# A change to a kernel

A Trainium2 kernel in Tile. Each change is traced through the code before it is run; then its result is given, and at the end why.

## The inputs

From the reference program:

~~~python
D_MODEL = 1024
BATCH = 1
SEQ = 512
DEPTH = 1
N_HEADS = 4
HEAD_DIM = D_MODEL // 8
MIX_W = N_HEADS * HEAD_DIM
N_BRANCH = 3
CHUNK = 64
GLA_RANK = 16
GLA_TAU = 16
CONV_K = 4
D_FF = 4 * D_MODEL
EPS = 1e-6
kernel_name = 'hybrid_mlstm_gla_gdn_block'
_first_inputs = setup_inputs
_narrow_inputs = setup_inputs
~~~

The reference program's inputs, by name, type and shape:

~~~text
x: float32 [1, 512, 1024]
w_in: float32 [1, 1024, 9248]
b_if: float32 [1, 8]
w_gla_lr: float32 [1, 16, 512]
b_gla: float32 [1, 512]
conv_gdn: float32 [1, 4, 1536]
a_log: float32 [1, 4]
dt_bias: float32 [1, 4]
g_norm_mix: float32 [1, 1024]
g_norm_mlp: float32 [1, 1024]
g_head_mlstm: float32 [1, 512]
g_head_gla: float32 [1, 512]
g_head_gdn: float32 [1, 512]
w_up: float32 [1, 3, 512, 1024]
w_out: float32 [1, 1024, 1024]
w_mlp_in: float32 [1, 1024, 4096]
w_mlp_out: float32 [1, 4096, 1024]
g_final: float32 [1024]
~~~

## The kernel

This version passes the check below. Parts that the changes do not touch are left out, as marked.

~~~python
from contextlib import ExitStack
import concourse.bass as bass
import concourse.tile as tile
from concourse import mybir
from concourse._compat import with_exitstack
F32 = mybir.dt.float32
F32R = mybir.dt.float32r
I32 = mybir.dt.int32
U32 = mybir.dt.uint32
AF = mybir.ActivationFunctionType
ALU = mybir.AluOpType
P = 128
D = 1024
S = 512
H = 4
NC = 4
MW = 512
# ... lines 18 to 24 stand in the diff
T_DK, T_DV, T_DQ, T_MQ, T_MK, T_LQ, T_LK, T_GATE = 0, 2, 4, 6, 8, 10, 12, 14
G_DZ, G_MV, G_MO, G_LV, G_LR = 0, 1, 2, 3, 4
@with_exitstack
# ... lines 28 to 34 stand in the diff
    mp = ctx.enter_context(tc.tile_pool(name="mp", bufs=4, space=bass.MemoryType.PSUM))
    def slot(name, dt=F32, n=S):
        t = sp.tile([P, SLOTN], dt, name=name, tag="s")
        return t[:, :n]
    def gps(name):
        return gp.tile([P, 512], F32, name=name, tag="g")
    def mps(name):
        return mp.tile([P, 512], F32, name=name, tag="m")
    def small(name, n, dt=F32, bufs=4):
        return tp.tile([P, n], dt, name=name, tag=f"t{n}", bufs=bufs)
    def h4(t):
        return t.rearrange("p (a b) -> p a b", a=4)
    def bc(col, n=P):
        return col.unsqueeze(2).broadcast_to([col.shape[0], col.shape[1], n])
    def rsqrt(o, v, n):
        i = small("rs_i", n, I32)
        t = small("rs_t", n)
        y = i.bitcast(F32)
        nc.vector.tensor_single_scalar(i, v.bitcast(I32), 1, op=ALU.logical_shift_right)
        nc.vector.tensor_scalar(i, i, -1.0, float(0x5F3759DF), op0=ALU.mult, op1=ALU.add)
        for k in range(3):
            nc.vector.tensor_mul(t, y, y)
            nc.vector.scalar_tensor_tensor(t, t, -0.5, v, op0=ALU.mult, op1=ALU.mult)
            nc.vector.scalar_tensor_tensor(o if k == 2 else y, t, 1.5, y, op0=ALU.add, op1=ALU.mult)
    cs = cp.tile([P, C_SRST], F32, name="cs")
    pr = cp.tile([P, P_N], F32, name="pr")
    nc.scalar.dma_start(pr, prm)
    nc.scalar.dma_start(cs[:, :C_LV], cst[:, :C_LV])
    ident = cs[:, C_ID:C_ID + P]
    ones = cp.tile([P, 1], F32, name="ones")
    nc.gpsimd.memset(ones, 1.0)
    xh = cp.tile([P, 8, S], F32R, name="uh", tag="uh")
    xl = cp.tile([P, 8, S], F32R, name="ul", tag="ul")
    def norm_tile(src, r, gcol, dh, dl, t, nm):
        for hf in range(2):
# ... lines 70 to 83 left out
    def row_rstd(halves, nm):
        ss = small(nm + "ss", 2)
        for hf in range(2):
            sq = slot(nm + "sq")
            nc.scalar.activation(sq, halves[hf], AF.Square, accum_out=ss[:, hf:hf + 1])
        v = small(nm + "v", 1)
        nc.vector.tensor_add(v, ss[:, 0:1], ss[:, 1:2])
        nc.vector.tensor_scalar(v, v, 1.0 / D, EPS, op0=ALU.mult, op1=ALU.add)
        r = small(nm + "r", 1)
        rsqrt(r, v, 1)
        return r
    for t in range(4):
        xs = [slot(f"x{t}{hf}") for hf in range(2)]
        for hf in range(2):
            nc.sync.dma_start(xs[hf], x[t * P:(t + 1) * P, hf * 512:(hf + 1) * 512])
# ... lines 99 to 105 stand in the diff
        return t
    def split_w(r, name):
        a, b = r.shape[1], r.shape[2]
        h_ = wp.tile([P, a, b], F32R, name=name + "h", tag="wh")
        l_ = wp.tile([P, a, b], F32R, name=name + "l", tag="wl")
        nc.scalar.copy(h_, r)
        nc.vector.tensor_sub(l_, r, h_.bitcast(F32))
        return h_, l_
    def mm3(ps, ah, al, bh, bl, first, last):
        nc.tensor.matmul(ps, al, bh, start=first, stop=False)
        nc.tensor.matmul(ps, ah, bl, start=False, stop=False)
        nc.tensor.matmul(ps, ah, bh, start=False, stop=last)
    def proj_cm(idx, name, evac):
        r = raw_tile(w_cm[idx], name + "r")
        for j in range(2):
            wh, wl = split_w(r[:, :, j * P:(j + 1) * P], f"{name}{j}")
            ps = gps(f"{name}p{j}")
            for k in range(8):
                mm3(ps, wh[:, k], wl[:, k], xh[:, k], xl[:, k], k == 0, k == 7)
            evac(j, ps)
    def proj_tm(g, name, evac):
        pss = [gps(f"{name}p{t}") for t in range(4)]
        for half in range(2):
            r = raw_tile(w_tm[g, half], f"{name}r{half}")
            for q in range(2):
                wh, wl = split_w(r[:, 2 * q:2 * q + 2], f"{name}{half}{q}")
                for t in range(4):
                    for kk in range(2):
                        k = half * 4 + q * 2 + kk
                        tt = slice(t * P, (t + 1) * P)
                        mm3(pss[t], xh[:, k, tt], xl[:, k, tt], wh[:, kk], wl[:, kk], k == 0, k == 7)
        for t in range(4):
            evac(t, pss[t])
    def silu_to(dst, ps, name):
# ... lines 140 to 147 stand in the diff
    rsc = tp.tile([P, 8, 32], F32, name="rsc", bufs=1)
    nc.sync.dma_start(rsc, w_sc)
    wsh = wp.tile([P, 8, P], F32R, name="wsh", tag="wh")
    wsl = wp.tile([P, 8, P], F32R, name="wsl", tag="wl")
    nc.gpsimd.memset(wsh.bitcast(F32), 0.0)
    nc.gpsimd.memset(wsl.bitcast(F32), 0.0)
    for d0, s0, n in ((0, 0, 20), (32, 20, 4), (64, 24, 4), (96, 28, 4)):
# ... lines 155 to 180 stand in the diff
    sgn = cs[:, C_SGN:C_SGN + 1]
    nc.vector.tensor_scalar(y, rows, pr[:, P_BIAS:P_BIAS + 1], sgn, op0=ALU.add, op1=ALU.mult)
    def softplus_(yt, nm):
        e = slot(nm + "e")
        nc.scalar.activation(e, yt, AF.Abs)
        nc.scalar.activation(e, e, AF.Exp, scale=-1.0)
        ln = slot(nm + "ln")
        nc.scalar.activation(ln, e, AF.Ln, bias=1.0)
        w = slot(nm + "w")
        nc.vector.tensor_scalar(w, e, 1.0, -1.0, op0=ALU.add, op1=ALU.add)
        nc.gpsimd.tensor_sub(e, e, w)
        nc.gpsimd.tensor_add(ln, ln, e)
        nc.vector.scalar_tensor_tensor(yt, yt, 0.0, ln, op0=ALU.max, op1=ALU.add)
# ... lines 194 to 209 left out
    scr = nc.dram_tensor("scr_rows", (12, S), F32, kind="Internal").ap()
# ... lines 211 to 221 left out
    b_c, B_c, a_c, lb_c = (col[:, :, g] for g in range(4))
    cw = cp.tile([P, 8, 16], F32, name="cw")
    def c44(i):
        return cw[:, i].rearrange("p (c h) -> p c h", c=4)
    NB, BETA, NBE, ENM, EKT, RK, RQ = range(7)
    nc.vector.tensor_scalar_mul(c44(NB), b_c, -1.0)
    nc.scalar.activation(c44(BETA), lb_c, AF.Exp)
    t16 = small("t16", 16)
    t44 = t16.rearrange("p (c h) -> p c h", c=4)
    nc.vector.tensor_add(t44, lb_c, b_c)
    nc.scalar.activation(c44(NBE), t44, AF.Exp)
    nc.vector.tensor_scalar_mul(c44(NBE), c44(NBE), -1.0)
    t16 = small("t16", 16)
# ... lines 235 to 244 stand in the diff
    ebl = cp.tile([P, 16], F32, name="ebl")
    for h in range(4):
        e = [slot(f"em{h}{u}").rearrange("p (c a b) -> p c a b", c=2, a=2) for u in range(2)]
        q_ = slot(f"qe{h}")
        msk = cs[:, C_M0:C_M0 + 256].rearrange("p (o a b) -> p o a b", o=1, a=2).broadcast_to([P, 2, 2, P])
        for u in range(2):
            for i in range(2):
                nc.scalar.dma_start(e[u][:, :, i, :], scr[4 * i + h, 256 * u:256 * u + 256].rearrange("(c t) -> c t", c=2).partition_broadcast(P))
            nc.scalar.activation(h4(q_)[:, 2 * u:2 * u + 2], e[u][:, :, 0, :], AF.Exp)
# ... lines 254 to 262 left out
    kn = []
    for c in range(4):
        pk = mps(f"pk{c}")
        for h in range(4):
            nc.tensor.transpose(pk[:, h * P:(h + 1) * P], kc[h][:, c * P:(c + 1) * P], ident)
        for h in range(4):
            sq = small("sqk", P)
            nc.scalar.activation(sq, pk[:, h * P:(h + 1) * P], AF.Square, accum_out=ssk[:, c * 4 + h:c * 4 + h + 1])
        v4 = small("v4", 4)
# ... lines 272 to 276 left out
    knT = []
    for h in range(4):
        pk = mps(f"pkt{h}")
# ... lines 280 to 284 left out
    bv = []
# ... lines 286 to 293 left out
    for h in range(4):
        sq = slot("sqq")
# ... lines 296 to 302 left out
    for h in range(4):
        for c in range(4):
            nc.scalar.activation(em[h][c // 2][:, c % 2], em[h][c // 2][:, c % 2], AF.Exp, bias=cw[:, NB, c * 4 + h:c * 4 + h + 1])
        for cp2 in range(2):
            pg = mps(f"pg{h}{cp2}")
            for cc in range(2):
                c = cp2 * 2 + cc
                kk = knT[h][:, c * P:(c + 1) * P]
                nc.tensor.matmul(pg[:, cc * 256:cc * 256 + P], kk, qc[h][:, c * P:(c + 1) * P], start=True, stop=True)
                nc.tensor.matmul(pg[:, cc * 256 + P:cc * 256 + 256], kk, kk, start=True, stop=True)
            ev = em[h][cp2].rearrange("p c a b -> p (c a b)")
            nc.vector.tensor_mul(ev, ev, pg)
        nc.gpsimd.tensor_mul(qe[h], qe[h], qc[h])
    scu = nc.dram_tensor("scr_u", (4, 4, 4, 32, 32), F32, kind="Internal").ap()
    scx = nc.dram_tensor("scr_x", (4, 4, 4, 32, 32), F32, kind="Internal").ap()
    for h in range(4):
        for i in range(4):
# ... lines 320 to 327 stand in the diff
    tm = tp.tile([64, 256], F32, name="tmU", bufs=1)
    for s in range(31, 0, -1):
        n = 32 - s
# ... lines 331 to 338 stand in the diff
        nc.gpsimd.dma_start(xb[32 * i:32 * i + 32].rearrange("p (c h t) -> p c h t", c=4, h=4), scx[:, :, i].rearrange("c h s t -> s c h t"))
    xb4 = xb.rearrange("p (c h t) -> p c h t", c=4, h=4)
    xn = slot("xn")
    nc.vector.transpose(xn, xb)
    xn4 = xn.rearrange("p (c h t) -> p c h t", c=4, h=4)
    for h in range(4):
        for i in range(4):
            sl = slice(32 * i, 32 * i + 32)
            for u in range(2):
                nc.gpsimd.tensor_copy(em[h][u][sl, :, 1, sl], xb4[sl, 2 * u:2 * u + 2, h, :])
    pY = mps("pY")
    for c in range(4):
        for h in range(4):
            o = (c * 4 + h) * 32
            for i in (0, 2):
                lo, hi = slice(32 * i, 32 * i + 32), slice(32 * i + 32, 32 * i + 64)
                nc.tensor.matmul(pY[hi, o:o + 32], em[h][c // 2][lo, c % 2, 1, hi], xn4[lo, c, h, :], start=True, stop=True)
    Yt = slot("Yt")
    for i in (0, 2):
        hi = slice(32 * i + 32, 32 * i + 64)
        nc.vector.tensor_scalar_mul(Yt[hi], pY[hi], -1.0)
    pZ = mps("pZ")
    pT = mps("pT")
    for c in range(4):
        for h in range(4):
            o = (c * 4 + h) * 32
            for i in (0, 2):
# ... lines 366 to 376 stand in the diff
            for u in range(2):
                nc.scalar.copy(em[h][u][lo, :, 1, hi], pZ[lo].rearrange("p (c h t) -> p c h t", c=4, h=4)[:, 2 * u:2 * u + 2, h])
    for half in range(2):
        pY = mps("pY2")
# ... lines 381 to 393 stand in the diff
    def branch_out(tok, gcol, nm):
        res = []
        for h in range(4):
            ps = mps(f"{nm}o{h}")
            for c in range(4):
                nc.tensor.transpose(ps[:, c * P:(c + 1) * P], tok[c][:, h * P:(h + 1) * P], ident)
            g = pr[:, gcol + h:gcol + h + 1]
            hh = slot(f"{nm}hh{h}", F32R)
            hl = slot(f"{nm}hl{h}", F32R)
            nc.scalar.mul(hh, ps, g)
# ... lines 404 to 469 stand in the diff
        def f(j, ps):
            t = slot(f"{nm}{h0 + j}")
            if scale is None:
                nc.scalar.copy(t, ps)
            else:
# ... lines 475 to 484 stand in the diff
        nc.gpsimd.memset(v[:, :, P:P + 1], 1.0)
# ... lines 486 to 515 stand in the diff
        d4 = small("d4", 4)
        nc.vector.scalar_tensor_tensor(d4, den, -1.0, den, op0=ALU.mult, op1=ALU.max)
        nc.vector.tensor_max(d4, d4, cw[:, ENM, t * 4:t * 4 + 4])
        r4 = small("r4", 4)
        nc.vector.reciprocal(r4, d4)
        ht = slot(f"hm{t}")
        ss = small("sso", 4)
        for h in range(4):
            hs = slice(h * P, (h + 1) * P)
            nc.vector.scalar_tensor_tensor(ht[:, hs], mnum[t][:, h, :P], r4[:, h:h + 1], smo[t][:, hs], op0=ALU.mult, op1=ALU.mult)
            sq = small("sqk", P)
            nc.scalar.activation(sq, ht[:, hs], AF.Square, accum_out=ss[:, h:h + 1])
        v4 = small("v4", 4)
        nc.vector.tensor_scalar(v4, ss, 1.0 / P, EPS, op0=ALU.mult, op1=ALU.add)
        f4 = small("f4", 4)
        rsqrt(f4, v4, 4)
        nc.gpsimd.tensor_mul(h4(ht), h4(ht), bc(f4))
        hm.append(ht)
    if dbg is not None:
# ... lines 535 to 671 stand in the diff
                sgs[j] = slot(f"sg{n}{dp}{j}")
                nc.scalar.activation(sgs[j], ps, AF.Sigmoid)
            if dp % 2 == 0:
                ru = raw_tile(w_up[n, dp // 2], f"up{n}{dp}")
            proj_cm(T_GATE + n * 4 + dp, f"gt{n}{dp}", gate_evac)
            uh, ul = split_w(ru[:, :, (dp % 2) * 256:(dp % 2) * 256 + 256], f"ups{n}{dp}")
            for j in range(2):
# ... lines 679 to 683 left out
                sg = sgs[j]
                if bi == 0:
                    nc.vector.tensor_mul(sg, sg, ps)
                    yt[d] = sg
                else:
                    nc.vector.tensor_mul(sg, sg, ps)
                    if bi == 1:
                        nc.gpsimd.tensor_add(yt[d], yt[d], sg)
                    else:
                        nc.vector.tensor_add(yt[d], yt[d], sg)
                        yh[d] = slot(f"yh{d}", F32R)
# ... lines 695 to 700 stand in the diff
        for t in range(4):
            x2[t][hf] = slot(f"x2{t}{hf}")
            nc.sync.dma_start(x2[t][hf], x[t * P:(t + 1) * P, hf * 512:(hf + 1) * 512])
        pss = [gps(f"wo{hf}{t}") for t in range(4)]
        for kh in range(2):
            r = raw_tile(w_out[hf, kh], f"wor{hf}{kh}")
            for q in range(2):
                wh, wl = split_w(r[:, 2 * q:2 * q + 2], f"wo{hf}{kh}{q}")
                for t in range(4):
                    ts_ = slice(t * P, (t + 1) * P)
# ... lines 711 to 721 left out
    for g in range(NG):
        hs_ = []
        for i in range(2):
            r = raw_tile(w_mi[g * 2 + i], f"mi{g}{i}")
            for j in range(2):
                wh, wl = split_w(r[:, :, j * P:(j + 1) * P], f"mi{g}{i}{j}")
                ps = gps(f"mip{g}{i}{j}")
                for k in range(8):
                    mm3(ps, wh[:, k], wl[:, k], uh2[:, k], ul2[:, k], k == 0, k == 7)
                rl = slot("rl")
                nc.scalar.activation(rl, ps, AF.Relu)
                a_h = slot("ah", F32R)
                a_l = slot("al", F32R)
                nc.scalar.activation(a_h, rl, AF.Square)
                nc.vector.tensor_mul(rl, rl, rl)
                nc.vector.tensor_sub(a_l, rl, a_h.bitcast(F32))
                hs_.append((a_h, a_l))
        wts = []
        for i in range(2):
            r = raw_tile(w_mo[g * 2 + i], f"mor{g}{i}")
            for j in range(2):
                wts.append(split_w(r[:, j:j + 1], f"mo{g}{i}{j}"))
        for t in range(4):
            ts_ = slice(t * P, (t + 1) * P)
            for hf in range(2):
                ps = gps(f"mop{g}{t}{hf}")
                hc = slice(hf * 512, hf * 512 + 512)
# ... lines 749 to 755 stand in the diff
        for hf in range(2):
            nc.vector.scalar_tensor_tensor(x2[t][hf], x2[t][hf], r, gf[:, hf * 512:hf * 512 + 512], op0=ALU.mult, op1=ALU.mult)
            nc.sync.dma_start(out[t * P:(t + 1) * P, hf * 512:hf * 512 + 512], x2[t][hf])
_INS = ['x', 'w_cm', 'w_tm', 'w_sc', 'w_up', 'w_out', 'w_mi', 'w_mo', 'w_lr', 'prm', 'cst', 'g_fin']
def _consts():
# ... lines 761 to 767 left out
    for n, L in enumerate((8, 4, 2, 1)):
        same = (s // (2 * L)) == (t // (2 * L))
# ... lines 770 to 779 left out
def _layout(inp):
# ... lines 781 to 783 left out
    o = dict(mq=0, mk=512, mv=1024, mo=1536, mi=2048, mf=2052, lq=2056, lk=2568, lv=3080, lr=3592, llr=4104,
             dq=4120, dk=4632, dv=5144, dz=5656, db=6168, da=6172, gates=6176)
# ... lines 786 to 794 left out
    w_mo = f('w_mlp_out')[0].reshape(16, 2, P, D).transpose(0, 2, 1, 3)
# ... lines 796 to 807 left out
    d = dict(x=f('x')[0], w_cm=w_cm, w_tm=w_tm, w_sc=w_sc, w_up=w_up, w_out=w_out, w_mi=w_mi, w_mo=w_mo,
             w_lr=f('w_gla_lr')[0], prm=p, cst=_consts(), g_fin=f('g_final'))
    return {k: np.ascontiguousarray(v) for k, v in d.items()}
def kernel(**inputs):
# ... lines 812 to 816 left out
    for name in _INS:
        a = lay[name]
        arrays[f"in_{name}_dram"] = a
        args.append(nc.dram_tensor(f"in_{name}_dram", a.shape, mybir.dt.from_np(a.dtype), kind="ExternalInput").ap())
# ... lines 821 to 825 left out
~~~

## The check

Each version is built for the chip and then run in the instruction-level simulator with its race detector on. The run must end, and the outputs must be finite and agree with the reference within bounds. A version can fail by a data race, a semaphore race, a deadlock, NaN or inf, wrong values, a read of memory that it has not written, or a refusal by the build. The simulator fills memory that was never written with NaN and refuses most reads of bytes that still belong to an earlier tile. Tile gives a tile its slot at its first write; tiles of one tag take their slots in the order in which the code first writes them, while other ready work may be reordered; a deadlock over slots is found when the kernel is built. The race detector takes semaphore waits and drains, with what follows from them, as order. Queue order serves between TensorE's matmuls and transposes, except in the row-tile case below; on another engine it does not order a compute instruction's write after an earlier compute instruction's read, whatever the distance. It also counts as data races, when nothing orders them, two engines on one PSUM bank and 32-partition quadrant, reads included; two matmuls from different row tiles of one tiling mode into one bank and quadrant; and two Pool instructions in which different Q7 cores both read or both write the same 16 partitions, the cores being counted from each operand's start partition. A wait on an engine's compute instruction covers its earlier compute instructions. Most reads of SBUF or PSUM bytes last written under another tensor's name are refused, padding included.

## Change 1, to the kernel above

~~~diff
--- before.py
+++ after.py
@@ -18,7 +18,7 @@
 DFF = 4096
 EPS = 1e-6
 NEG = -1.0e30
-NSLOT = 44
+NSLOT = 55
 SLOTN = 516
 C_ID, C_M0, C_M1, C_SGN, C_LV, C_RST, C_SRST, C_N = 0, 128, 256, 384, 385, 1025, 1537, 2049
 P_GMIX, P_GMLP, P_GM, P_GL, P_GD, P_BGLA, P_CONV, P_BIAS, P_ALOG, P_N = 0, 8, 16, 20, 24, 28, 32, 80, 81, 82
@@ -28,7 +28,7 @@
 def hybrid_block(ctx, tc, x, w_cm, w_tm, w_sc, w_up, w_out, w_mi, w_mo, w_lr, prm, cst, g_fin, out, dbg=None):
     nc = tc.nc
     cp = ctx.enter_context(tc.tile_pool(name="cp", bufs=1))
-    wp = ctx.enter_context(tc.tile_pool(name="wp", bufs=4))
+    wp = ctx.enter_context(tc.tile_pool(name="wp", bufs=3))
     sp = ctx.enter_context(tc.tile_pool(name="sp", bufs=NSLOT))
     tp = ctx.enter_context(tc.tile_pool(name="tp", bufs=2))
     gp = ctx.enter_context(tc.tile_pool(name="gp", bufs=4, space=bass.MemoryType.PSUM))
@@ -99,7 +99,7 @@
         r = row_rstd(xs, f"x{t}")
         norm_tile(xs, r, P_GMIX, xh, xl, t, "u")
     def raw_tile(src, name):
-        t = wp.tile([P, 2048], F32, name=name, tag="raw", bufs=3)
+        t = wp.tile([P, 2048], F32, name=name, tag="raw", bufs=2)
         a, b = src.shape[1], src.shape[2]
         t = t.rearrange("p (a b) -> p a b", a=a)
         nc.sync.dma_start(t, src)
@@ -140,8 +140,6 @@
         sg = slot(name)
         nc.scalar.activation(sg, ps, AF.Sigmoid)
         nc.vector.tensor_mul(dst, sg, ps)
-    dz = [slot(f"dz{t}") for t in range(4)]
-    proj_tm(G_DZ, "dz", lambda t, ps: silu_to(dz[t], ps, "dzs"))
     nc.scalar.dma_start(cs[:, C_LV:], cst[:, C_LV:C_SRST])
     srst = slot("srst")
     nc.scalar.dma_start(srst, cst[:, C_SRST:])
@@ -155,26 +153,10 @@
         nc.scalar.copy(wsh[:, :, d0:d0 + n], rsc[:, :, s0:s0 + n])
         nc.vector.tensor_sub(wsl[:, :, d0:d0 + n], rsc[:, :, s0:s0 + n], wsh[:, :, d0:d0 + n].bitcast(F32))
     psc = gps("psc")
-    for k in range(8):
-        mm3(psc, wsh[:, k], wsl[:, k], xh[:, k], xl[:, k], k == 0, k == 7)
-    kc = [None] * 4
-    vc = [None] * 4
-    qc = [None] * 4
-    def conv_evac(which, dst, h0):
-        def f(j, ps):
-            h = h0 + j
-            w = lambda i: pr[:, P_CONV + (which * 4 + h) * 4 + i:P_CONV + (which * 4 + h) * 4 + i + 1]
-            a = slot(f"cv{which}{h}")
-            nc.scalar.mul(a, ps, w(3))
-            for d in (1, 2, 3):
-                nc.vector.scalar_tensor_tensor(a[:, d:], ps[:, :S - d], w(3 - d), a[:, d:], op0=ALU.mult, op1=ALU.add)
-            sg = slot("cvs")
-            nc.scalar.activation(sg, a, AF.Sigmoid)
-            nc.gpsimd.tensor_mul(a, a, sg)
-            dst[h] = a
-        return f
-    for i in range(2):
-        proj_cm(T_DK + i, f"dk{i}", conv_evac(1, kc, 2 * i))
+    for t in range(4):
+        tt = slice(t * P, (t + 1) * P)
+        for k in range(8):
+            mm3(psc[:, tt], wsh[:, k], wsl[:, k], xh[:, k, tt], xl[:, k, tt], k == 0, k == 7)
     rows = slot("rows")
     nc.scalar.copy(rows, psc)
     y = slot("scy")
@@ -235,10 +217,26 @@
     t44 = t16.rearrange("p (c h) -> p c h", c=4)
     nc.vector.tensor_add(t44, B_c, pcm[:, :16].rearrange("p (c h) -> p c h", c=4))
     nc.scalar.activation(c44(ENM), t44, AF.Exp, scale=-1.0)
+    kc = [None] * 4
+    vc = [None] * 4
+    qc = [None] * 4
+    def conv_evac(which, dst, h0):
+        def f(j, ps):
+            h = h0 + j
+            w = lambda i: pr[:, P_CONV + (which * 4 + h) * 4 + i:P_CONV + (which * 4 + h) * 4 + i + 1]
+            a = slot(f"cv{which}{h}")
+            nc.scalar.mul(a, ps, w(3))
+            for d in (1, 2, 3):
+                nc.vector.scalar_tensor_tensor(a[:, d:], ps[:, :S - d], w(3 - d), a[:, d:], op0=ALU.mult, op1=ALU.add)
+            sg = slot("cvs")
+            nc.scalar.activation(sg, a, AF.Sigmoid)
+            nc.gpsimd.tensor_mul(a, a, sg)
+            dst[h] = a
+        return f
     for i in range(2):
+        proj_cm(T_DK + i, f"dk{i}", conv_evac(1, kc, 2 * i))
+        proj_cm(T_DQ + i, f"dq{i}", conv_evac(0, qc, 2 * i))
         proj_cm(T_DV + i, f"dv{i}", conv_evac(2, vc, 2 * i))
-    for i in range(2):
-        proj_cm(T_DQ + i, f"dq{i}", conv_evac(0, qc, 2 * i))
     em = []
     qe = []
     bl = cp.tile([P, 16], F32, name="bl")
@@ -320,8 +318,8 @@
             sl = slice(32 * i, 32 * i + 32)
             for u in range(2):
                 nc.gpsimd.dma_start(scu[2 * u:2 * u + 2, h, i].rearrange("c s t -> s c t"), em[h][u][sl, :, 1, sl])
-    U = tp.tile([64, 32, 32], F32, name="U", tag="big", bufs=3)
-    X = tp.tile([64, 32, 32], F32, name="X", tag="big", bufs=3)
+    U = tp.tile([64, 32, 32], F32, name="U", tag="big", bufs=2)
+    X = tp.tile([64, 32, 32], F32, name="X", tag="big", bufs=2)
     nc.gpsimd.dma_start(U, scu.rearrange("c h i s t -> (c h i) s t"))
     nc.vector.tensor_scalar_mul(X, cs[:64, C_ID:C_ID + 32].rearrange("p (o b) -> p o b", o=1).broadcast_to([64, 32, 32]), 0.0)
     nc.vector.tensor_scalar_add(X.rearrange("p a b -> p (a b)")[:, ::33], X.rearrange("p a b -> p (a b)")[:, ::33], 1.0)
@@ -331,8 +329,8 @@
         t_ = tm[:, :s * n].rearrange("p (a b) -> p a b", a=s)
         ucol = U[:, 0:s, s:s + 1].broadcast_to([64, s, n])
         xrow = X[:, s:s + 1, s:].broadcast_to([64, s, n])
-        nc.vector.tensor_mul(t_, ucol, xrow)
-        nc.vector.tensor_sub(X[:, 0:s, s:], X[:, 0:s, s:], t_)
+        nc.gpsimd.tensor_mul(t_, ucol, xrow)
+        nc.gpsimd.tensor_sub(X[:, 0:s, s:], X[:, 0:s, s:], t_)
     nc.gpsimd.dma_start(scx.rearrange("c h i s t -> (c h i) s t"), X)
     xb = slot("xb")
     for i in range(4):
@@ -366,11 +364,13 @@
                 lo, hi = slice(32 * i, 32 * i + 32), slice(32 * i + 32, 32 * i + 64)
                 nc.tensor.matmul(pZ[lo, o:o + 32], Yt[hi, o:o + 32], em[h][c // 2][hi, c % 2, 1, hi], start=True, stop=True)
             nc.tensor.matmul(pT[32:64, o:o + 32], em[h][c // 2][32:64, c % 2, 1, 32:64], Yt[32:64, o:o + 32], start=True, stop=True)
-    Tn = tp.tile([P, 16, 64], F32, name="Tn", tag="big", bufs=3)
-    nc.gpsimd.memset(Tn[0:32, :, 32:64], 0.0)
-    nc.vector.tensor_copy(Tn[0:32, :, 0:32], xn[0:32].rearrange("p (a t) -> p a t", a=16))
-    nc.vector.tensor_copy(Tn[32:64, :, 32:64], xn[32:64].rearrange("p (a t) -> p a t", a=16))
-    nc.vector.tensor_copy(Tn[32:64, :, 0:32], pT[32:64].rearrange("p (a t) -> p a t", a=16))
+    Tn = [slot(f"Tn{u}").rearrange("p (a t) -> p a t", a=8) for u in range(2)]
+    for u in range(2):
+        us = slice(256 * u, 256 * u + 256)
+        nc.gpsimd.memset(Tn[u][0:32, :, 32:64], 0.0)
+        nc.vector.tensor_copy(Tn[u][0:32, :, 0:32], xn[0:32, us].rearrange("p (a t) -> p a t", a=8))
+        nc.vector.tensor_copy(Tn[u][32:64, :, 32:64], xn[32:64, us].rearrange("p (a t) -> p a t", a=8))
+        nc.vector.tensor_copy(Tn[u][32:64, :, 0:32], pT[32:64, us].rearrange("p (a t) -> p a t", a=8))
     for h in range(4):
         for i in (0, 2):
             lo, hi = slice(32 * i, 32 * i + 32), slice(32 * i + 32, 32 * i + 64)
@@ -381,13 +381,13 @@
         for c in (2 * half, 2 * half + 1):
             for h in range(4):
                 o = ((c - 2 * half) * 4 + h) * 64
-                nc.tensor.matmul(pY[64:128, o:o + 64], em[h][c // 2][0:64, c % 2, 1, 64:128], Tn[0:64, c * 4 + h, :], start=True, stop=True)
-        nc.vector.tensor_scalar_mul(Tn[64:128, half * 8:half * 8 + 8, :], pY[64:128].rearrange("p (a t) -> p a t", a=8), -1.0)
+                nc.tensor.matmul(pY[64:128, o:o + 64], em[h][c // 2][0:64, c % 2, 1, 64:128], Tn[half][0:64, (c - 2 * half) * 4 + h, :], start=True, stop=True)
+        nc.vector.tensor_scalar_mul(Tn[half][64:128], pY[64:128].rearrange("p (a t) -> p a t", a=8), -1.0)
         pZ = mps("pZ2")
         for c in (2 * half, 2 * half + 1):
             for h in range(4):
                 o = ((c - 2 * half) * 4 + h) * 64
-                nc.tensor.matmul(pZ[0:64, o:o + 64], Tn[64:128, c * 4 + h, :], em[h][c // 2][64:128, c % 2, 1, 64:128], start=True, stop=True)
+                nc.tensor.matmul(pZ[0:64, o:o + 64], Tn[half][64:128, (c - 2 * half) * 4 + h, :], em[h][c // 2][64:128, c % 2, 1, 64:128], start=True, stop=True)
         for h in range(4):
             nc.scalar.copy(em[h][half][0:64, :, 1, 64:128],
                            pZ[0:64].rearrange("p (c h t) -> p c h t", c=2, h=4)[:, :, h])
@@ -404,66 +404,7 @@
             nc.vector.scalar_tensor_tensor(hl, ps, g, hh.bitcast(F32), op0=ALU.mult, op1=ALU.subtract)
             res.append((hh, hl))
         return res
-    Sst = None
-    hd = []
-    for c in range(4):
-        ch = slice(c * P, (c + 1) * P)
-        if c:
-            pk = mps(f"pks{c}")
-            for h in range(4):
-                nc.tensor.matmul(pk[:, h * P:(h + 1) * P], knT[h][:, ch], Sst[:, h * P:(h + 1) * P], start=True, stop=True)
-            r_ = slot(f"r{c}")
-            for h in range(4):
-                hs = slice(h * P, (h + 1) * P)
-                nc.vector.scalar_tensor_tensor(r_[:, hs], pk[:, hs], cw[:, NBE, c * 4 + h:c * 4 + h + 1], bv[c][:, hs],
-                                               op0=ALU.mult, op1=ALU.add)
-        else:
-            r_ = bv[0]
-        pn = mps(f"pvn{c}")
-        for h in range(4):
-            nc.tensor.matmul(pn[:, h * P:(h + 1) * P], em[h][c // 2][:, c % 2, 1], r_[:, h * P:(h + 1) * P], start=True, stop=True)
-        vn = slot(f"vn{c}")
-        nc.scalar.copy(vn, pn)
-        po = mps(f"po{c}")
-        for h in range(4):
-            hs = slice(h * P, (h + 1) * P)
-            if c:
-                nc.tensor.matmul(po[:, hs], qe[h][:, ch], Sst[:, hs], start=True, stop=False)
-            nc.tensor.matmul(po[:, hs], em[h][c // 2][:, c % 2, 0], vn[:, hs], start=(c == 0), stop=True)
-        if c < 3:
-            kt = slot(f"kt{c}")
-            nc.gpsimd.tensor_mul(h4(kt), h4(kn[c]), bc(cw[:, EKT, c * 4:c * 4 + 4]))
-            pu = mps(f"pu{c}")
-            for h in range(4):
-                nc.tensor.matmul(pu[:, h * P:(h + 1) * P], kt[:, h * P:(h + 1) * P], vn[:, h * P:(h + 1) * P], start=True, stop=True)
-            Sn = slot(f"S{c}")
-            if c:
-                for h in range(4):
-                    hs = slice(h * P, (h + 1) * P)
-                    nc.vector.scalar_tensor_tensor(Sn[:, hs], Sst[:, hs], ebl[:, h * 4 + c:h * 4 + c + 1], pu[:, hs],
-                                                   op0=ALU.mult, op1=ALU.add)
-            else:
-                nc.scalar.copy(Sn, pu)
-            Sst = Sn
-        ss = small("sso", 4)
-        for h in range(4):
-            sq = small("sqk", P)
-            nc.scalar.activation(sq, po[:, h * P:(h + 1) * P], AF.Square, scale=cw[:, RQ, c * 4 + h:c * 4 + h + 1],
-                                 accum_out=ss[:, h:h + 1])
-        v4 = small("v4", 4)
-        nc.vector.tensor_scalar(v4, ss, 1.0 / P, EPS, op0=ALU.mult, op1=ALU.add)
-        f4 = small("f4", 4)
-        rsqrt(f4, v4, 4)
-        nc.vector.tensor_mul(f4, f4, cw[:, RQ, c * 4:c * 4 + 4])
-        t = slot(f"hd{c}")
-        for h in range(4):
-            hs = slice(h * P, (h + 1) * P)
-            nc.vector.scalar_tensor_tensor(t[:, hs], po[:, hs], f4[:, h:h + 1], dz[c][:, hs], op0=ALU.mult, op1=ALU.mult)
-        hd.append(t)
-    if dbg is not None:
-        for c in range(4):
-            nc.sync.dma_start(dbg["hd"][c * P:(c + 1) * P], hd[c])
-    hdT = branch_out(hd, P_GD, "hd")
+    p_gdn = tc.cur_priority
     mq = [None] * 4
     mk = [None] * 4
     def keep(dst, h0, nm, scale=None):
@@ -475,10 +416,6 @@
                 nc.scalar.mul(t, ps, scale)
             dst[h0 + j] = t
         return f
-    for i in range(2):
-        proj_cm(T_MQ + i, f"mq{i}", keep(mq, 2 * i, "mqs", float(P) ** -0.5))
-    for i in range(2):
-        proj_cm(T_MK + i, f"mk{i}", keep(mk, 2 * i, "mks"))
     mv = []
     def mv_evac(t, ps):
         v = slot(f"mv{t}", n=516).rearrange("p (h d) -> p h d", h=4)
@@ -486,30 +423,98 @@
         nc.scalar.copy(v[:, :, :P], h4(ps))
         mv.append(v)
     proj_tm(G_MV, "mv", mv_evac)
+    mnum = [slot(f"mnum{t}", n=516).rearrange("p (h d) -> p h d", h=4) for t in range(4)]
+    for i in range(2):
+        proj_cm(T_MQ + i, f"mq{i}", keep(mq, 2 * i, "mqs", float(P) ** -0.5))
+        proj_cm(T_MK + i, f"mk{i}", keep(mk, 2 * i, "mks"))
+        for h in (2 * i, 2 * i + 1):
+            nm = slot(f"nm{h}")
+            nc.scalar.dma_start(nm, scr[8 + h].partition_broadcast(P))
+            md = slot(f"md{h}")
+            nc.gpsimd.tensor_add(h4(md), h4(nm), cs[:, C_M0:C_M0 + P].rearrange("p (o b) -> p o b", o=1).broadcast_to([P, 4, P]))
+            pt = []
+            for j in range(4):
+                e = slot(f"me{h}{j}")
+                bias = a_c[:, j, h:h + 1]
+                nc.scalar.activation(e[:, j * P:(j + 1) * P], md[:, j * P:(j + 1) * P], AF.Exp, bias=bias)
+                if j < 3:
+                    nc.scalar.activation(e[:, (j + 1) * P:], nm[:, (j + 1) * P:], AF.Exp, bias=bias)
+                pq = mps(f"mqk{h}{j}")
+                nc.tensor.matmul(pq[:, j * P:], mk[h][:, j * P:(j + 1) * P], mq[h][:, j * P:], start=True, stop=True)
+                nc.vector.tensor_mul(e[:, j * P:], e[:, j * P:], pq[:, j * P:])
+                pt.append(e)
+            for t in range(4):
+                pn = mps(f"mn{h}{t}")
+                for j in range(t + 1):
+                    nc.tensor.matmul(pn[:, :P + 1], pt[j][:, t * P:(t + 1) * P], mv[j][:, h, :], start=(j == 0), stop=(j == t))
+                nc.scalar.copy(mnum[t][:, h, :], pn[:, :P + 1])
+    def prio(p):
+        return tc.high_priority(offset=tc.cur_priority - p)
+    dz = [slot(f"dz{t}") for t in range(4)]
+    proj_tm(G_DZ, "dz", lambda t, ps: silu_to(dz[t], ps, "dzs"))
+    with prio(p_gdn):
+        Sst = None
+        hd = []
+        for c in range(4):
+            ch = slice(c * P, (c + 1) * P)
+            if c:
+                pk = mps(f"pks{c}")
+                for h in range(4):
+                    nc.tensor.matmul(pk[:, h * P:(h + 1) * P], knT[h][:, ch], Sst[:, h * P:(h + 1) * P], start=True, stop=True)
+                r_ = slot(f"r{c}")
+                for h in range(4):
+                    hs = slice(h * P, (h + 1) * P)
+                    nc.vector.scalar_tensor_tensor(r_[:, hs], pk[:, hs], cw[:, NBE, c * 4 + h:c * 4 + h + 1], bv[c][:, hs],
+                                                   op0=ALU.mult, op1=ALU.add)
+            else:
+                r_ = bv[0]
+            pn = mps(f"pvn{c}")
+            for h in range(4):
+                nc.tensor.matmul(pn[:, h * P:(h + 1) * P], em[h][c // 2][:, c % 2, 1], r_[:, h * P:(h + 1) * P], start=True, stop=True)
+            vn = slot(f"vn{c}")
+            nc.scalar.copy(vn, pn)
+            po = mps(f"po{c}")
+            for h in range(4):
+                hs = slice(h * P, (h + 1) * P)
+                if c:
+                    nc.tensor.matmul(po[:, hs], qe[h][:, ch], Sst[:, hs], start=True, stop=False)
+                nc.tensor.matmul(po[:, hs], em[h][c // 2][:, c % 2, 0], vn[:, hs], start=(c == 0), stop=True)
+            if c < 3:
+                kt = slot(f"kt{c}")
+                nc.gpsimd.tensor_mul(h4(kt), h4(kn[c]), bc(cw[:, EKT, c * 4:c * 4 + 4]))
+                pu = mps(f"pu{c}")
+                for h in range(4):
+                    nc.tensor.matmul(pu[:, h * P:(h + 1) * P], kt[:, h * P:(h + 1) * P], vn[:, h * P:(h + 1) * P], start=True, stop=True)
+                Sn = slot(f"S{c}")
+                if c:
+                    for h in range(4):
+                        hs = slice(h * P, (h + 1) * P)
+                        nc.vector.scalar_tensor_tensor(Sn[:, hs], Sst[:, hs], ebl[:, h * 4 + c:h * 4 + c + 1], pu[:, hs],
+                                                       op0=ALU.mult, op1=ALU.add)
+                else:
+                    nc.scalar.copy(Sn, pu)
+                Sst = Sn
+            ss = small("sso", 4)
+            for h in range(4):
+                sq = small("sqk", P)
+                nc.scalar.activation(sq, po[:, h * P:(h + 1) * P], AF.Square, scale=cw[:, RQ, c * 4 + h:c * 4 + h + 1],
+                                     accum_out=ss[:, h:h + 1])
+            v4 = small("v4", 4)
+            nc.vector.tensor_scalar(v4, ss, 1.0 / P, EPS, op0=ALU.mult, op1=ALU.add)
+            f4 = small("f4", 4)
+            rsqrt(f4, v4, 4)
+            nc.vector.tensor_mul(f4, f4, cw[:, RQ, c * 4:c * 4 + 4])
+            t = slot(f"hd{c}")
+            for h in range(4):
+                hs = slice(h * P, (h + 1) * P)
+                nc.vector.scalar_tensor_tensor(t[:, hs], po[:, hs], f4[:, h:h + 1], dz[c][:, hs], op0=ALU.mult, op1=ALU.mult)
+            hd.append(t)
+        if dbg is not None:
+            for c in range(4):
+                nc.sync.dma_start(dbg["hd"][c * P:(c + 1) * P], hd[c])
+        hdT = branch_out(hd, P_GD, "hd")
     smo = [slot(f"smo{t}") for t in range(4)]
     proj_tm(G_MO, "mo", lambda t, ps: nc.scalar.activation(smo[t], ps, AF.Sigmoid))
-    mnum = [slot(f"mnum{t}", n=516).rearrange("p (h d) -> p h d", h=4) for t in range(4)]
-    for h in range(4):
-        nm = slot(f"nm{h}")
-        nc.scalar.dma_start(nm, scr[8 + h].partition_broadcast(P))
-        md = slot(f"md{h}")
-        nc.gpsimd.tensor_add(h4(md), h4(nm), cs[:, C_M0:C_M0 + P].rearrange("p (o b) -> p o b", o=1).broadcast_to([P, 4, P]))
-        pt = []
-        for j in range(4):
-            e = slot(f"me{h}{j}")
-            bias = a_c[:, j, h:h + 1]
-            nc.scalar.activation(e[:, j * P:(j + 1) * P], md[:, j * P:(j + 1) * P], AF.Exp, bias=bias)
-            if j < 3:
-                nc.scalar.activation(e[:, (j + 1) * P:], nm[:, (j + 1) * P:], AF.Exp, bias=bias)
-            pq = mps(f"mqk{h}{j}")
-            nc.tensor.matmul(pq[:, j * P:], mk[h][:, j * P:(j + 1) * P], mq[h][:, j * P:], start=True, stop=True)
-            nc.vector.tensor_mul(e[:, j * P:], e[:, j * P:], pq[:, j * P:])
-            pt.append(e)
-        for t in range(4):
-            pn = mps(f"mn{h}{t}")
-            for j in range(t + 1):
-                nc.tensor.matmul(pn[:, :P + 1], pt[j][:, t * P:(t + 1) * P], mv[j][:, h, :], start=(j == 0), stop=(j == t))
-            nc.scalar.copy(mnum[t][:, h, :], pn[:, :P + 1])
     hm = []
     for t in range(4):
         den = mnum[t][:, :, P]
@@ -535,137 +540,10 @@
         for c in range(4):
             nc.sync.dma_start(dbg["hm"][c * P:(c + 1) * P], hm[c])
     hmT = branch_out(hm, P_GM, "hm")
-    lq = [None] * 4
-    lk = [None] * 4
-    for i in range(2):
-        proj_cm(T_LQ + i, f"lq{i}", keep(lq, 2 * i, "lqs", float(P) ** -0.5))
-    for i in range(2):
-        proj_cm(T_LK + i, f"lk{i}", keep(lk, 2 * i, "lks"))
-    lv = [slot(f"lv{t}") for t in range(4)]
-    proj_tm(G_LV, "lv", lambda t, ps: nc.scalar.copy(lv[t], ps))
-    lr = [slot(f"lr{t}") for t in range(4)]
-    proj_tm(G_LR, "lr", lambda t, ps: silu_to(lr[t], ps, "lrs"))
-    lsum = cp.tile([P, 16], F32, name="lsum")
-    elt = cp.tile([P, 16], F32, name="elt")
-    lAT, lqe, lkt = [], [], [None] * 3
-    pkt = []
-    ktT = []
-    lrw = slot("lrw")
-    nc.gpsimd.memset(lrw, 0.0)
-    nc.scalar.dma_start(lrw[4:20, :], w_lr)
-    for h in range(4):
-        pz = mps(f"pz{h}")
-        nc.tensor.matmul(pz, lrw[:, h * P:(h + 1) * P], rows, start=True, stop=True)
-        yb = slot(f"lb{h}")
-        nc.vector.tensor_scalar(yb, pz, pr[:, P_BGLA + h:P_BGLA + h + 1], -1.0, op0=ALU.add, op1=ALU.mult)
-        softplus_(yb, "lg")
-        nc.vector.tensor_scalar_mul(yb, yb, -1.0 / 16.0)
-        b = slot(f"lbs{h}")
-        nc.vector.tensor_tensor_scan(b, cs[:, C_RST:C_RST + S], yb, 0.0, op0=ALU.mult, op1=ALU.add)
-        nc.vector.tensor_copy(lsum[:, 4 * h:4 * h + 4], h4(b)[:, :, P - 1])
-        nc.scalar.activation(elt[:, 4 * h:4 * h + 4], lsum[:, 4 * h:4 * h + 4], AF.Exp)
-        qe_ = slot(f"lqe{h}")
-        nc.scalar.activation(qe_[:, P:], b[:, P:], AF.Exp)
-        nc.gpsimd.tensor_mul(qe_[:, P:], qe_[:, P:], lq[h][:, P:])
-        ke_ = slot(f"lke{h}")
-        for c in range(3):
-            nc.scalar.activation(ke_[:, c * P:(c + 1) * P], b[:, c * P:(c + 1) * P], AF.Exp, scale=-1.0,
-                                 bias=lsum[:, 4 * h + c:4 * h + c + 1])
-        nc.gpsimd.tensor_mul(ke_[:, :3 * P], ke_[:, :3 * P], lk[h][:, :3 * P])
-        At = slot(f"lAT{h}")
-        nc.gpsimd.memset(At, 0.0)
-        A4 = h4(At)
-        pd = mps(f"ld{h}")
-        for c in range(4):
-            ch = slice(c * P, (c + 1) * P)
-            nc.tensor.matmul(pd[:, ch], lk[h][:, ch], lq[h][:, ch], start=True, stop=True)
-        def lmask(i):
-            m = cs[:, C_LV + i * P:C_LV + (i + 1) * P].bitcast(U32)
-            return m.rearrange("p (o b) -> p o b", o=1).broadcast_to([P, 4, P])
-        nc.vector.copy_predicated(A4, lmask(4), h4(pd))
-        for li_, L in enumerate((64, 32, 16, 8, 4, 2, 1)):
-            nb = S // (2 * L)
-            b3 = b.rearrange("p (n x) -> p n x", x=2 * L)
-            ref = b3[:, :, L - 1:L].broadcast_to([P, nb, L])
-            w = slot("lw")
-            w3 = w.rearrange("p (n x) -> p n x", x=2 * L)
-            nc.vector.tensor_sub(w3[:, :, :L], ref, b3[:, :, :L])
-            nc.gpsimd.tensor_sub(w3[:, :, L:], b3[:, :, L:], ref)
-            nc.scalar.activation(w, w, AF.Exp)
-            k3 = lk[h].rearrange("p (n x) -> p n x", x=2 * L)
-            q3 = lq[h].rearrange("p (n x) -> p n x", x=2 * L)
-            nc.vector.tensor_mul(w3[:, :, :L], w3[:, :, :L], k3[:, :, :L])
-            nc.vector.tensor_mul(w3[:, :, L:], w3[:, :, L:], q3[:, :, L:])
-            pl = mps(f"ll{h}{L}")
-            if L >= 16:
-                for c in range(4):
-                    for i in range(64 // L):
-                        o = c * P + i * 2 * L
-                        po_ = i * 2 * L
-                        nc.tensor.matmul(pl[po_:po_ + L, o + L:o + 2 * L], w[:, o:o + L], w[:, o + L:o + 2 * L], start=True, stop=True)
-                for i in range(64 // L):
-                    po_ = i * 2 * L
-                    nc.vector.tensor_copy(A4[po_:po_ + L, :, po_ + L:po_ + 2 * L], h4(pl)[po_:po_ + L, :, po_ + L:po_ + 2 * L])
-            else:
-                for c in range(4):
-                    ch = slice(c * P, (c + 1) * P)
-                    nc.tensor.matmul(pl[:, ch], w[:, ch], w[:, ch], start=True, stop=True)
-                nc.vector.copy_predicated(A4, lmask(li_ - 3), h4(pl))
-        lAT.append(At)
-        lqe.append(qe_)
-        ktT.append(ke_)
-    for c in range(3):
-        pk = mps(f"lpk{c}")
-        for h in range(4):
-            nc.tensor.transpose(pk[:, h * P:(h + 1) * P], ktT[h][:, c * P:(c + 1) * P], ident)
-        t = slot(f"lkt{c}")
-        nc.scalar.copy(t, pk)
-        lkt[c] = t
-    Sst = None
-    hl_ = []
-    for c in range(4):
-        ch = slice(c * P, (c + 1) * P)
-        po = mps(f"lo{c}")
-        for h in range(4):
-            hs = slice(h * P, (h + 1) * P)
-            nc.tensor.matmul(po[:, hs], lAT[h][:, ch], lv[c][:, hs], start=True, stop=(c == 0))
-            if c:
-                nc.tensor.matmul(po[:, hs], lqe[h][:, ch], Sst[:, hs], start=False, stop=True)
-        if c < 3:
-            pu = mps(f"lu{c}")
-            for h in range(4):
-                hs = slice(h * P, (h + 1) * P)
-                nc.tensor.matmul(pu[:, hs], lkt[c][:, hs], lv[c][:, hs], start=True, stop=True)
-            Sn = slot(f"lS{c}")
-            if c:
-                for h in range(4):
-                    hs = slice(h * P, (h + 1) * P)
-                    nc.vector.scalar_tensor_tensor(Sn[:, hs], Sst[:, hs], elt[:, h * 4 + c:h * 4 + c + 1], pu[:, hs],
-                                                   op0=ALU.mult, op1=ALU.add)
-            else:
-                nc.scalar.copy(Sn, pu)
-            Sst = Sn
-        ss = small("sso", 4)
-        for h in range(4):
-            sq = small("sqk", P)
-            nc.scalar.activation(sq, po[:, h * P:(h + 1) * P], AF.Square, accum_out=ss[:, h:h + 1])
-        v4 = small("v4", 4)
-        nc.vector.tensor_scalar(v4, ss, 1.0 / P, EPS, op0=ALU.mult, op1=ALU.add)
-        f4 = small("f4", 4)
-        rsqrt(f4, v4, 4)
-        t = slot(f"hl{c}")
-        for h in range(4):
-            hs = slice(h * P, (h + 1) * P)
-            nc.vector.scalar_tensor_tensor(t[:, hs], po[:, hs], f4[:, h:h + 1], lr[c][:, hs], op0=ALU.mult, op1=ALU.mult)
-        hl_.append(t)
-    if dbg is not None:
-        for c in range(4):
-            nc.sync.dma_start(dbg["hl"][c * P:(c + 1) * P], hl_[c])
-    hlT = branch_out(hl_, P_GL, "hl")
     yt = [None] * 8
     yh = [None] * 8
     yl = [None] * 8
-    for bi, (n, hT) in enumerate(((2, hdT), (0, hmT), (1, hlT))):
+    def merge(bi, n, hT):
         for dp in range(4):
             sgs = [None, None]
             def gate_evac(j, ps):
@@ -695,6 +573,136 @@
                         yl[d] = slot(f"yl{d}", F32R)
                         nc.scalar.copy(yh[d], yt[d])
                         nc.vector.tensor_sub(yl[d], yt[d], yh[d].bitcast(F32))
+    merge(0, 2, hdT)
+    lq = [None] * 4
+    lk = [None] * 4
+    lv = [slot(f"lv{t}") for t in range(4)]
+    proj_tm(G_LV, "lv", lambda t, ps: nc.scalar.copy(lv[t], ps))
+    lsum = cp.tile([P, 16], F32, name="lsum")
+    elt = cp.tile([P, 16], F32, name="elt")
+    lAT, lqe, lkt = [], [], [None] * 3
+    pkt = []
+    ktT = []
+    lrw = slot("lrw")
+    nc.gpsimd.memset(lrw, 0.0)
+    nc.scalar.dma_start(lrw[4:20, :], w_lr)
+    for i in range(2):
+        proj_cm(T_LQ + i, f"lq{i}", keep(lq, 2 * i, "lqs", float(P) ** -0.5))
+        proj_cm(T_LK + i, f"lk{i}", keep(lk, 2 * i, "lks"))
+        for h in (2 * i, 2 * i + 1):
+            pz = mps(f"pz{h}")
+            nc.tensor.matmul(pz, lrw[:, h * P:(h + 1) * P], rows, start=True, stop=True)
+            yb = slot(f"lb{h}")
+            nc.vector.tensor_scalar(yb, pz, pr[:, P_BGLA + h:P_BGLA + h + 1], -1.0, op0=ALU.add, op1=ALU.mult)
+            softplus_(yb, "lg")
+            nc.vector.tensor_scalar_mul(yb, yb, -1.0 / 16.0)
+            b = slot(f"lbs{h}")
+            nc.vector.tensor_tensor_scan(b, cs[:, C_RST:C_RST + S], yb, 0.0, op0=ALU.mult, op1=ALU.add)
+            nc.vector.tensor_copy(lsum[:, 4 * h:4 * h + 4], h4(b)[:, :, P - 1])
+            nc.scalar.activation(elt[:, 4 * h:4 * h + 4], lsum[:, 4 * h:4 * h + 4], AF.Exp)
+            qe_ = slot(f"lqe{h}")
+            nc.scalar.activation(qe_[:, P:], b[:, P:], AF.Exp)
+            nc.gpsimd.tensor_mul(qe_[:, P:], qe_[:, P:], lq[h][:, P:])
+            ke_ = slot(f"lke{h}")
+            for c in range(3):
+                nc.scalar.activation(ke_[:, c * P:(c + 1) * P], b[:, c * P:(c + 1) * P], AF.Exp, scale=-1.0,
+                                     bias=lsum[:, 4 * h + c:4 * h + c + 1])
+            nc.gpsimd.tensor_mul(ke_[:, :3 * P], ke_[:, :3 * P], lk[h][:, :3 * P])
+            At = slot(f"lAT{h}")
+            nc.gpsimd.memset(At, 0.0)
+            A4 = h4(At)
+            pd = mps(f"ld{h}")
+            for c in range(4):
+                ch = slice(c * P, (c + 1) * P)
+                nc.tensor.matmul(pd[:, ch], lk[h][:, ch], lq[h][:, ch], start=True, stop=True)
+            def lmask(i):
+                m = cs[:, C_LV + i * P:C_LV + (i + 1) * P].bitcast(U32)
+                return m.rearrange("p (o b) -> p o b", o=1).broadcast_to([P, 4, P])
+            nc.vector.copy_predicated(A4, lmask(4), h4(pd))
+            for li_, L in enumerate((64, 32, 16, 8, 4, 2, 1)):
+                nb = S // (2 * L)
+                b3 = b.rearrange("p (n x) -> p n x", x=2 * L)
+                ref = b3[:, :, L - 1:L].broadcast_to([P, nb, L])
+                w = slot("lw")
+                w3 = w.rearrange("p (n x) -> p n x", x=2 * L)
+                nc.vector.tensor_sub(w3[:, :, :L], ref, b3[:, :, :L])
+                nc.gpsimd.tensor_sub(w3[:, :, L:], b3[:, :, L:], ref)
+                nc.scalar.activation(w, w, AF.Exp)
+                k3 = lk[h].rearrange("p (n x) -> p n x", x=2 * L)
+                q3 = lq[h].rearrange("p (n x) -> p n x", x=2 * L)
+                nc.vector.tensor_mul(w3[:, :, :L], w3[:, :, :L], k3[:, :, :L])
+                nc.vector.tensor_mul(w3[:, :, L:], w3[:, :, L:], q3[:, :, L:])
+                pl = mps(f"ll{h}{L}")
+                if L >= 16:
+                    for c in range(4):
+                        for i in range(64 // L):
+                            o = c * P + i * 2 * L
+                            po_ = i * 2 * L
+                            nc.tensor.matmul(pl[po_:po_ + L, o + L:o + 2 * L], w[:, o:o + L], w[:, o + L:o + 2 * L], start=True, stop=True)
+                    for i in range(64 // L):
+                        po_ = i * 2 * L
+                        nc.vector.tensor_copy(A4[po_:po_ + L, :, po_ + L:po_ + 2 * L], h4(pl)[po_:po_ + L, :, po_ + L:po_ + 2 * L])
+                else:
+                    for c in range(4):
+                        ch = slice(c * P, (c + 1) * P)
+                        nc.tensor.matmul(pl[:, ch], w[:, ch], w[:, ch], start=True, stop=True)
+                    nc.vector.copy_predicated(A4, lmask(li_ - 3), h4(pl))
+            lAT.append(At)
+            lqe.append(qe_)
+            ktT.append(ke_)
+    merge(1, 0, hmT)
+    p_gla = tc.cur_priority
+    lr = [slot(f"lr{t}") for t in range(4)]
+    proj_tm(G_LR, "lr", lambda t, ps: silu_to(lr[t], ps, "lrs"))
+    for c in range(3):
+        pk = mps(f"lpk{c}")
+        for h in range(4):
+            nc.tensor.transpose(pk[:, h * P:(h + 1) * P], ktT[h][:, c * P:(c + 1) * P], ident)
+        t = slot(f"lkt{c}")
+        nc.scalar.copy(t, pk)
+        lkt[c] = t
+    Sst = None
+    hl_ = []
+    for c in range(4):
+        ch = slice(c * P, (c + 1) * P)
+        po = mps(f"lo{c}")
+        for h in range(4):
+            hs = slice(h * P, (h + 1) * P)
+            nc.tensor.matmul(po[:, hs], lAT[h][:, ch], lv[c][:, hs], start=True, stop=(c == 0))
+            if c:
+                nc.tensor.matmul(po[:, hs], lqe[h][:, ch], Sst[:, hs], start=False, stop=True)
+        if c < 3:
+            pu = mps(f"lu{c}")
+            for h in range(4):
+                hs = slice(h * P, (h + 1) * P)
+                nc.tensor.matmul(pu[:, hs], lkt[c][:, hs], lv[c][:, hs], start=True, stop=True)
+            Sn = slot(f"lS{c}")
+            if c:
+                for h in range(4):
+                    hs = slice(h * P, (h + 1) * P)
+                    nc.vector.scalar_tensor_tensor(Sn[:, hs], Sst[:, hs], elt[:, h * 4 + c:h * 4 + c + 1], pu[:, hs],
+                                                   op0=ALU.mult, op1=ALU.add)
+            else:
+                nc.scalar.copy(Sn, pu)
+            Sst = Sn
+        ss = small("sso", 4)
+        for h in range(4):
+            sq = small("sqk", P)
+            nc.scalar.activation(sq, po[:, h * P:(h + 1) * P], AF.Square, accum_out=ss[:, h:h + 1])
+        v4 = small("v4", 4)
+        nc.vector.tensor_scalar(v4, ss, 1.0 / P, EPS, op0=ALU.mult, op1=ALU.add)
+        f4 = small("f4", 4)
+        rsqrt(f4, v4, 4)
+        t = slot(f"hl{c}")
+        for h in range(4):
+            hs = slice(h * P, (h + 1) * P)
+            nc.vector.scalar_tensor_tensor(t[:, hs], po[:, hs], f4[:, h:h + 1], lr[c][:, hs], op0=ALU.mult, op1=ALU.mult)
+        hl_.append(t)
+    if dbg is not None:
+        for c in range(4):
+            nc.sync.dma_start(dbg["hl"][c * P:(c + 1) * P], hl_[c])
+    hlT = branch_out(hl_, P_GL, "hl")
+    merge(2, 1, hlT)
     x2 = [[None, None] for _ in range(4)]
     for hf in range(2):
         xr = []
@@ -749,7 +757,7 @@
                 for k in range(4):
                     mm3(ps, hs_[k][0][:, ts_], hs_[k][1][:, ts_], wts[k][0][:, 0, hc], wts[k][1][:, 0, hc], k == 0, k == 3)
                 nc.vector.tensor_add(x2[t][hf], x2[t][hf], ps)
-    gf = tp.tile([P, D], F32, name="gf", tag="big", bufs=3)
+    gf = tp.tile([P, D], F32, name="gf", tag="big", bufs=2)
     nc.sync.dma_start(gf, g_fin.partition_broadcast(P))
     for t in range(4):
         r = row_rstd(x2[t], f"z{t}")
~~~

### Trace

1. The diff, hunk by hunk.
   - `NSLOT` 44 to 55 (tag `s`, 516 fp32 each).
   - `wp` pool `bufs` 4 to 3 (tags `wh`, `wl`).
   - `raw` `bufs` 3 to 2.
   - The `dz` projection is removed here and reappears later.
   - `psc` is built by four column groups; the conv code moves below.
   - `proj_cm` for DK, DQ, DV is interleaved.
   - `U`, `X` tag `big` goes to 2 buffers.
   - The 31-trip solve moves from VectorE to GpSimd.
   - `Tn` becomes two `s` slots, with the readers of `Tn` reindexed.
   - The GDN scan moves later, under `prio(p_gdn)`.
   - The mLSTM code is interleaved per head pair.
   - The merge loop becomes `merge(bi, n, hT)`, called three times.
   - GLA is interleaved, with `lr` after `merge(1, 0, hmT)`.
   - `gf` goes to `big` with 2 buffers.

2. Space. One slot is 516 x 4 = 2064 bytes, padded to 2080, so eleven more add 22880. One `wh` tile is at least 8 x 128 x 4 = 4096, so `wh` and `wl` give back 8192; `raw` gives back 8192 and `big` 4096. The net change is +2400. Visible totals:
   - slots 114400, `uh` and `ul` 32768, `wh` and `wl` 24576, `raw` 16384, `big` 8192
   - `cs` 6176, `pr` 352, `tmU` 1024, `rsc` 1024, the 128-wide small tag 2048
   - `cw` and the 16-wide constants about 770, other small tags about 670

   The sum is about 208400 against about 212800. A few tiles lie in left-out lines, so the total is not closed, but the printed part leaves about 4.4 KB.

3. `psc` groups. For t = 0, columns 0..127 receive 24 matmuls, the first with `start=True`; t = 1 then starts on columns 128..255. Does the second start destroy the first? The Trainium skill's PSUM page says `first_mm` clears written bits over the bank, not data. Group t has ended before group t+1 starts, so columns 0..127 keep their sums. At t = 3, columns 384..511 complete the bank, and `rows` copies it afterwards. Sound.

4. GpSimd solve. At s = 31, n = 1, `t_` is [64, 31, 1]; at s = 16, 256 elements; at s = 1, 31. `tm` has 256 columns, so the maximum s(32 - s) = 256 fits. All operands are in SBUF, legal for Pool. `t_`, `U` and `X` all start at partition 0, so each core reads what the same core wrote. `X` is first written by VectorE and `U` by a DMA; Tile tracks both. `U` and `X` need two `big` buffers at once and `gf` comes much later, so two suffice.

5. `Tn`. Column index c*4+h in 0..15 becomes half c//2 and (c - 2*half)*4+h in 0..7. For c = 3, h = 3: half 1, index 7. The slices `us` of `xn` and `pT` are 256 wide, that is 8 x 32, matching (c*4+h)*32. Rows 0..63 are filled by the memset and three copies, and rows 64..127 by the scaled write before `pZ2` reads them. No unwritten byte is read.

6. `merge`. The old order was (bi, n) = (0,2), (1,0), (2,1); the calls are the same. `yt`, `yh`, `yl` are lists from the outer scope, only item-assigned. `ru` is set at dp = 0 and 2 within one call and reused at 1 and 3. With two `raw` buffers, `ru` holds one while each `proj_cm` takes the other, which is released after its splits. Closes.

7. mLSTM interleave. For i = 0, heads 0 and 1 read `mq[0..1]`, `mk[0..1]`, written by the two projections just above, and `mv` from `proj_tm` before them. `mnum` column 128 arrives with `pn[:, :P + 1]`. In GDN, `dz[c]` is evacuated before `hd` in code order. Priority changes which ready work goes first, not the tracked dependencies.

8. `wh`/`wl` with 3 buffers, in the projections. In `proj_cm` one pair is live per j, and in `proj_tm` one pair per q, each released after its matmuls. `wsh`, `wsl` hold one pair until `psc` is done. Three suffice there.

9. `wh`/`wl` with 3 buffers, in the MLP tail, whose code the diff leaves as it was. The lines are `for i in range(2)`, `for j in range(2)`, `wts.append(split_w(r[:, j:j + 1], ...))`, so four `wh` and four `wl` tiles are made before the loop over t. `split_w` passes no `bufs`, so the pool count, now 3, applies. Does any of the four die before the fourth is needed? The loop is `for t`, `for hf`, `for k in range(4): mm3(ps, ..., wts[k][0][:, 0, hc], wts[k][1][:, 0, hc], k == 0, k == 3)`. Each (t, hf) group reads all four pairs, so `wts[0]` is last read at t = 3, hf = 1.

10. By hand for g = 0. The splits of `mi` come first and their tiles are released after their matmuls. Then `mo00`, `mo01`, `mo10` take the three `wh` buffers. `mo11` must wait for the release of `mo00`, which needs the k = 0 matmuls of all eight groups (t, hf). Group (0,0) cannot reach k = 3 without `mo11`, so its `tensor_add` from `ps` cannot run.

11. Could reordering get all eight k = 0 matmuls issued first? Each group opens `gps(...)`, tag `g`, with 4 PSUM buffers. Groups (0,0), (0,1), (1,0), (1,1) can open. Group (2,0) needs a `g` bank back, and a bank is released only after its group's add, which needs k = 3 and thus `mo11`. So `mo11` waits for `mo00`, `mo00` waits for group (3,1), and that group waits for a bank held by a group that waits for `mo11`. The cycle is closed. The same holds for `wl`. With 4 buffers the fourth pair had its own place.

12. Weighing. The cycle in steps 9 to 11 depends only on printed counts: four live pairs, three buffers, eight groups, four banks. No schedule escapes it, and slot cycles are found while the kernel is built, before any simulated value. The remaining SBUF total of step 2 could refuse earlier only if unseen tiles took more than about 4.4 KB. The forecast is a deadlock over the `wh` and `wl` slots in the MLP output stage.

Verdict before the run: it deadlocks (chance of passing: 3 in 100).

### Result

The version deadlocked.

~~~text
DeadlockException: Deadlock detected!
Tile mi11_6227 (needed by I-6228, InstDMACopy from kernel.py::105) is waiting for a slot of tag 'raw' of pool 'wp' (bufs=2); all of that tag's slots are held by mi10_6153, mor01_6031.
Tile mo011h_6037 (needed by I-6039, InstTensorCopy from kernel.py::111) is waiting for a slot of tag 'wh' of pool 'wp' (bufs=3); all of that tag's slots are held by mo000h_6023, mo001h_6027, mo010h_6033.
Tile mop020_6097 (needed by I-6098, InstMatmult from kernel.py::115) is waiting for a slot of tag 'g' of pool 'gp' (bufs=4); all of that tag's slots are held by mop000_6041, mop001_6055, mop010_6069, mop011_6083.
If the tiles on a line above must be live at the same time, raise bufs= for their tag or give some of them another tag.
  line 830, in kernel: with tile.TileContext(nc) as tc:
~~~

## Trying a fix

Steps 9 to 11 found this cycle: `mo011h` waits for `wh` (bufs=3) held by `mo000h`, `mo001h`, `mo010h`, and `mop020` waits for `g` (bufs=4) held by `mop000` to `mop011`. The `raw` line, `mi11` behind `mi10` and `mor01`, is a consequence: `mor01` awaits its last split.

~~~diff
--- before.py
+++ after.py
@@ -745,17 +745,16 @@
                 nc.vector.tensor_sub(a_l, rl, a_h.bitcast(F32))
                 hs_.append((a_h, a_l))
-        wts = []
         for i in range(2):
             r = raw_tile(w_mo[g * 2 + i], f"mor{g}{i}")
-            for j in range(2):
-                wts.append(split_w(r[:, j:j + 1], f"mo{g}{i}{j}"))
-        for t in range(4):
-            ts_ = slice(t * P, (t + 1) * P)
-            for hf in range(2):
-                ps = gps(f"mop{g}{t}{hf}")
-                hc = slice(hf * 512, hf * 512 + 512)
-                for k in range(4):
-                    mm3(ps, hs_[k][0][:, ts_], hs_[k][1][:, ts_], wts[k][0][:, 0, hc], wts[k][1][:, 0, hc], k == 0, k == 3)
-                nc.vector.tensor_add(x2[t][hf], x2[t][hf], ps)
+            wts = [split_w(r[:, j:j + 1], f"mo{g}{i}{j}") for j in range(2)]
+            for t in range(4):
+                ts_ = slice(t * P, (t + 1) * P)
+                for hf in range(2):
+                    ps = gps(f"mop{g}{i}{t}{hf}")
+                    hc = slice(hf * 512, hf * 512 + 512)
+                    for j in range(2):
+                        k = 2 * i + j
+                        mm3(ps, hs_[k][0][:, ts_], hs_[k][1][:, ts_], wts[j][0][:, 0, hc], wts[j][1][:, 0, hc], j == 0, j == 1)
+                    nc.vector.tensor_add(x2[t][hf], x2[t][hf], ps)
     gf = tp.tile([P, D], F32, name="gf", tag="big", bufs=2)
     nc.sync.dma_start(gf, g_fin.partition_broadcast(P))
~~~

Each group in `g` now needs two weight pairs, which three buffers hold, so it closes and frees its bank before a third pair is required. The eight groups run once per `i`, and `x2` receives the same four products in two sums, a change of rounding only. No SBUF is added. What remains is a fault that the build's deadlock hid: a race around the moved solve or `Tn`. Chance of passing: 80 in 100.

The patched version passed the check.

The run confirms that the two-pair groups build and compute within bounds, and that the fault the forecast feared, a race around the moved solve or `Tn`, does not stop the check; the patched version was not run on a chip. The patch cures the cycle and keeps every line of the change. It gives up summing all four products in one bank: `x2` takes sixteen adds per `g` instead of eight.

## Why change 1 failed

The rule that decides the case is Tile's: a slot returns only after its tile's last access. If that access has to wait, directly or through the slots of another tag, for a matmul that needs a tile still waiting for the slot, and no other slot of the tag can come free, no order of the instructions helps. The message, raised while the kernel was built, bears this out.

Before the change `wp` had `bufs=4`, so all four pairs of one `g` had a place without any of them being released. `split_w` names no `bufs` of its own and took the new pool default silently.

On a chip. The build stops while the instructions are being ordered, so no program exists and nothing reaches a chip.

The trace in hindsight. Steps 9 to 11 decided it. The message adds a `raw` line that the trace did not foresee.

Step 2's +2400 recounts as 22880 - 8192 - 8192 - 4096, and its listed parts do sum to about 208400. The total rested on left-out lines; the patched version keeps those pool sizes and passed, so the space doubt is settled.

Steps 6 and 8 hold: the patched version keeps `merge`, the two `raw` buffers and the three `wh` and `wl` buffers in the projections.

To carry over. When a pool's default `bufs` is cut, count the live tiles at every call that inherits it, including code the diff leaves untouched, and check whether the consumers that would free the first tile also wait for the last one, directly or through the slots of another tag, as here through the `g` banks.
